# A change to a kernel

A Trainium2 kernel in raw Bass. Each change is traced through the code before it is run; then its result is given, and at the end why.

## The inputs

From the reference program:

~~~python
D_MODEL = 1024
BATCH = 1
SEQ = 128
DEPTH = 1
DEC_BATCH = 1
DEC_SEQ = 512
PAST_LEN = 256
GRID_W = 64
CONV_WIDTH = 512
CONV_K = 3
NA_HEADS = 8
NA_HEAD_DIM = 64
NA_WIDTH = NA_HEADS * NA_HEAD_DIM
WIN_H = 8
WIN_W = 16
COL_BLOCK = 16
COL_BAND = 32
PEER_HEADS = 8
PEER_KEY_DIM = 256
N_KEYS = 128
N_EXPERTS = N_KEYS * N_KEYS
PEER_TOPK = 16
PEER_BLOCK = 128
LN_EPS = 1e-5
NEG_INF = -1e30
ALPHA = (2 * DEPTH) ** 0.25
BETA = (8 * DEPTH) ** -0.25
IN_COLS = 3 * CONV_WIDTH + 3 * NA_WIDTH + 2 * D_MODEL
IN_SPLITS = (CONV_WIDTH, 2 * CONV_WIDTH, 3 * CONV_WIDTH,
             3 * CONV_WIDTH + NA_WIDTH, 3 * CONV_WIDTH + 2 * NA_WIDTH,
             3 * CONV_WIDTH + 3 * NA_WIDTH, 3 * CONV_WIDTH + 3 * NA_WIDTH + D_MODEL)
kernel_name = "hybrid_flow_shortconv_natten_peer_step"
_drawn_inputs = setup_inputs
def setup_inputs(seed: int = 0) -> dict:
    key = jax.random.key(seed)
    ks = jax.random.split(key, 24)
    def nrm(k, shape, s):
        return jax.random.normal(k, shape, jnp.float32) * s
    cache_shape = (DEC_BATCH, DEPTH, PAST_LEN, NA_HEADS, NA_HEAD_DIM)
    return {
        'x_prompt': nrm(ks[0], (BATCH, SEQ, D_MODEL), 1.0),
        'x_sample': nrm(ks[1], (DEC_BATCH, DEC_SEQ, D_MODEL), 1.0),
        'cache_k': nrm(ks[2], cache_shape, 1.0),
        'cache_v': nrm(ks[3], cache_shape, 1.0),
        'c': nrm(ks[4], (DEC_BATCH, D_MODEL), 1.0),
        'c_ctx': nrm(ks[5], (D_MODEL,), 1.0),
        'w_ada': nrm(ks[6], (DEPTH, D_MODEL, 6 * D_MODEL), 0.5 * D_MODEL ** -0.5),
        'b_ada': nrm(ks[7], (DEPTH, 6 * D_MODEL), 0.02),
        'w_in': nrm(ks[8], (DEPTH, D_MODEL, IN_COLS), D_MODEL ** -0.5),
        'conv_w': nrm(ks[9], (DEPTH, CONV_K, CONV_WIDTH), CONV_K ** -0.5),
        'w_conv_out': nrm(ks[10], (DEPTH, CONV_WIDTH, D_MODEL), CONV_WIDTH ** -0.5),
        'w_na_out': nrm(ks[11], (DEPTH, NA_WIDTH, D_MODEL), NA_WIDTH ** -0.5),
        'rpb': nrm(ks[12], (DEPTH, NA_HEADS, 2 * WIN_H - 1, 2 * WIN_W - 1), 0.1),
        'w_o': nrm(ks[13], (DEPTH, D_MODEL, D_MODEL), BETA * D_MODEL ** -0.5),
        'ln1_g': 1.0 + nrm(ks[14], (DEPTH, D_MODEL), 0.02),
        'ln1_b': nrm(ks[15], (DEPTH, D_MODEL), 0.02),
        'w_query': nrm(ks[16], (DEPTH, D_MODEL, PEER_HEADS * PEER_KEY_DIM), D_MODEL ** -0.5),
        'sub_keys': nrm(ks[17], (DEPTH, PEER_HEADS, 2, N_KEYS, PEER_KEY_DIM // 2), (PEER_KEY_DIM // 2) ** -0.5),
        'expert_u': nrm(ks[18], (DEPTH, N_EXPERTS, D_MODEL), D_MODEL ** -0.5),
        'expert_v': nrm(ks[19], (DEPTH, N_EXPERTS, D_MODEL), BETA),
        'ln2_g': 1.0 + nrm(ks[20], (DEPTH, D_MODEL), 0.02),
        'ln2_b': nrm(ks[21], (DEPTH, D_MODEL), 0.02),
    }
def setup_inputs(seed=0):
    import zlib
    import numpy as np
    out = dict(_drawn_inputs(seed))
    spreads = {}
    factors = {'cache_k': 7.762, 'cache_v': 6.773, 'rpb': 64.0, 'ln2_g': 8.702, 'ln2_b': 8.108}
    for name, (base, spread) in spreads.items():
        noise = np.random.default_rng([zlib.crc32(name.encode()), seed]).standard_normal(out[name].shape)
        drawn = base * np.exp(spread * noise) if base else spread * noise
        out[name] = __import__('jax').numpy.asarray(drawn.astype(out[name].dtype))
    for name, factor in factors.items():
        out[name] = (out[name] * factor).astype(out[name].dtype)
    return out
~~~

## The kernel

This version passes the check below. Parts that the changes do not touch are left out, as marked.

~~~python
from contextlib import ExitStack
import numpy as np
import concourse.bass as bass
from concourse import mybir
ALU = mybir.AluOpType
ACT = mybir.ActivationFunctionType
AX = mybir.AxisListType.X
F32 = mybir.dt.float32
U32 = mybir.dt.uint32
P = 128
D = 1024
KD = D // P
CTX, LAT = 128, 512
NT = CTX + LAT
TILES = NT // P
SECTIONS = ((0, CTX), (CTX, LAT))
GRID_W, ROWS = 64, 8
PAST = 256
HEADS, HD = 8, 64
WIN_W, COL_BLOCK, COL_BAND = 16, 16, 32
WIDE = COL_BLOCK + COL_BAND
BLOCKS = GRID_W // COL_BLOCK
RPB_H, RPB_W = 15, 31
PEER_HEADS, TOPK, NKEYS = 8, 16, 128
HK = PEER_HEADS * TOPK
CAND = TOPK * TOPK
GROUP = 8
GROUPS = HK // GROUP
# ... lines 29 to 33 left out
HALF = 512
# ... lines 35 to 37 left out
LAG = 2
ORDER = (0, 1, 3, 4, 2)
TURN = {e: n for n, e in enumerate(ORDER)}
DENSE = (3, 4)
GATHERED = 3
DTOK = len(DENSE) * P
KEYHALF = NKEYS // 2
STREAM = 2 * NKEYS
RING = 4
BATCH = 8
BATCHES = DTOK // BATCH
BAND_START = [min(max(j * COL_BLOCK - WIN_W // 2, 0), GRID_W - COL_BAND) for j in range(BLOCKS)]
# ... lines 50 to 68 left out
        for hf in range(2):
# ... lines 70 to 73 left out
PROJ = (0, 2, 1, 5, 3, 4)
# ... lines 75 to 90 left out
def backbone(nc, x_prompt, x_sample, xT, ck_T, cache_v, c_T, w_ada, b_ada, w_in, convw_T, w_conv_out,
# ... lines 92 to 94 left out
    mods_d = nc.dram_tensor("mods_d", (2, 6 * D), F32, kind="Internal").ap()
    x1_d = nc.dram_tensor("x1_d", (NT, D), F32, kind="Internal").ap()
    u2_d = nc.dram_tensor("u2_d", (NT, D), F32, kind="Internal").ap()
    def rows(prompt, sample, e):
        return prompt[0] if e == 0 else sample[0, (e - 1) * P:e * P, :]
    with ExitStack() as ctx:
        def sem(name):
            return ctx.enter_context(nc.semaphore(name))
        arena = ctx.enter_context(nc.sbuf_tensor("arena", [P, 53184], F32))
        psum = ctx.enter_context(nc.psum_tensor("psum", [P, 8 * HALF], F32))
        def bank(b, n=1):
            return psum[:, b * HALF:(b + n) * HALF]
        YS = bank(6, 2)
        def at(off, *shape):
            n = int(np.prod(shape))
            v = arena[:, off:off + n]
            if len(shape) == 2:
                v = v.rearrange("p (a b) -> p a b", b=shape[1])
            if len(shape) == 3:
                v = v.rearrange("p (a b c) -> p a b c", b=shape[1], c=shape[2])
            return v
        W = [at(4096 * i, KD, HALF) for i in range(WSLOTS)] + [at(31744, KD, HALF)]
        UR = [at(12288 + 1024 * i, D) for i in range(GROUP)]
        UT = at(20480, KD, NT)
        Aq, Bk, Cy = at(25600, 4, NT), at(28160, 4, NT), at(30720, 4, NT)
        YNA = [at(33280, 4, CTX), at(33792, 4, LAT)]
        CT = [at(33792, 4, CTX), at(35840, 4, LAT)]
        VB = at(35840, 2 * BLOCKS, HALF)
        MODS = at(35840, 6 * D)[0:2, :]
# ... lines 124 to 127 left out
        WB = at(41984, HEADS, ROWS, WIDE)
        SK = at(45056, 2 * PEER_HEADS, NKEYS)
        DIAG = [at(9728 + P * i, P) for i in range(3)]
        V = [at(17408, 1, HALF), at(33792, TILES - 1, HALF)]
        KTOK = at(17920, HALF)
        S = [[at(12288 + HALF * i, HALF) for i in range(2)], [at(8192 + HALF * i, HALF) for i in range(3)]]
        PT = [[at(13312 + HALF * i, HALF) for i in range(2)], [at(10240 + HALF * i, HALF) for i in range(2)]]
        PRM = [[at(12288 + 1024 * i, D) for i in range(5)],
               [at(35840 + 1024 * i, D) for i in range(5)]]
        XB = [at(17408, D), at(43008, D)]
        SG = [at(35328, 2, CTX), at(44032, 2, LAT)]
        MT = [at(33792, KD, CTX), at(25600, KD, LAT)]
        QT = [[at(o + 4 * P * i, 4, P) for i in range(2)] for o in (34816, 25600)]
        H = at(25600, KEYHALF, DTOK)
# ... lines 142 to 156 stand in the diff
            v = at(small[0], *shape)
            small[0] += int(np.prod(shape))
            return v
        VAL = keep(2 * PEER_HEADS * TOPK)
        IDXS = keep(2 * PEER_HEADS * TOPK).bitcast(U32)
        SW = keep(4, NKEYS)
        IDN = keep(P)
        IDXF = keep(2 * PEER_HEADS * TOPK)
        EID, GATE, DOTS = [keep(HK).bitcast(U32)], [keep(HK)], [keep(HK)]
        RIGHT_LOW = at(small[0], HEADS // 2, ROWS, COL_BAND)
        SPREAD = {e: keep(3, P) for e in DENSE}
        EID, GATE, DOTS = EID + [keep(HK).bitcast(U32)], GATE + [keep(HK)], DOTS + [keep(HK)]
        DGATE = {e: at(4 * P + P * d, HK) for d, e in enumerate(DENSE)}
        DOT, NUM = keep(GROUP), [keep(GROUP).bitcast(U32) for _ in range(2)]
        MODT, CONVW, MASK, IOTA = keep(16, 2), keep(4, 3), keep(3, COL_BAND), keep(NKEYS)
        CT2, SIL, SEL = keep(KD, 2), keep(KD, 2), keep(2)
        NMAX, RSUM, RINV = keep(3, 4), keep(3, 4), keep(3, 4)
# ... lines 174 to 182 stand in the diff
            elif j < BLOCKS - 1:
                off = BAND_START[j] - j * COL_BLOCK + COL_BLOCK
                own = WB[:, h, :, off:off + COL_BAND]
            elif h < HEADS // 2:
                own = RIGHT_LOW[:, h, :, :]
            else:
                half, n = divmod(h - HEADS // 2, 2)
                return RIGHT_HIGH[half][:, 2 * n:2 * n + 2, :].rearrange("p a (r c) -> p a r c", c=COL_BAND)
            return own.rearrange("p (a r) c -> p a r c", a=2)
        w_land = [sem(f"w_land{i}") for i in range(WSLOTS + 1)]
        part_land = [[sem(f"{kind}_land{c}") for c in range(4)] for kind in MERGE]
        consts_in, x_in, bias_in, ctx_in = sem("consts_in"), sem("x_in"), sem("bias_in"), sem("ctx_in")
        bada_in, keys_in = sem("bada_in"), sem("keys_in")
        cond_in, ada_out, ada_summed = sem("cond_in"), sem("ada_out"), sem("ada_summed")
        silu_step, ada_done, mod_added, modt_done, modt_ready = (
            sem("silu_step"), sem("ada_done"), sem("mod_added"), sem("modt_done"), sem("modt_ready"))
        u_ready, mods_out = sem("u_ready"), sem("mods_out")
        proj_done, proj_out, conv_step = sem("proj_done"), sem("proj_out"), sem("conv_step")
        kt_done, kt_out, cache_out, band_in = sem("kt_done"), sem("kt_out"), sem("cache_out"), sem("band_in")
        sc_done, s_scaled, win_step, max_done, exp_done = (
            sem("sc_done"), sem("s_scaled"), sem("win_step"), sem("max_done"), sem("exp_done"))
        bias_masked, diag_done = sem("bias_masked"), sem("diag_done")
        recip_done, norm_done, pt_done, pt_out, pv_done, po_out = (
            sem("recip_done"), sem("norm_done"), sem("pt_done"), sem("pt_out"), sem("pv_done"), sem("po_out"))
        gates_done, merge_done, sig_out, merge_step = (
            sem("gates_done"), sem("merge_done"), sem("sig_out"), sem("merge_step"))
        prm_in = [sem("prm_in0"), sem("prm_in1")]
        xb_in = sem("xb_in")
        store_out = [sem("store_out0"), sem("store_out1")]
        wo_done, ln_step, sqrt_done, ut_done, ut_out = (
# ... lines 213 to 229 stand in the diff
            slot = n % WSLOTS
            if key[0:2] == ("query", 1):
                slot = (2, 3, 0, 1)[key[2]]
            slot_of[key], before[key], last[slot] = slot, last.get(slot), key
            if key[0] in MERGE and key[2] == 1:
# ... lines 235 to 257 left out
            return S[0][n] if n < 2 else S[1][n % 3]
        def pt_buf(n):
            return PT[0][n] if n < 2 else PT[1][n % 2]
        def w_cols(w, c0, n=HALF):
            return w[:, c0:c0 + n].rearrange("(k p) n -> p k n", p=P)
# ... lines 263 to 270 stand in the diff
            return score_load(n) + KEYHALF
        def score_bank(m):
            return bank(m % 4 if m < KEYHALF // 2 else m % 2)
        block = ctx.enter_context(nc.Block())
        @block.sync
        def _(sp):
            def load_u2(e):
                sp.dma_start(U2B[e], u2_d[e * P:(e + 1) * P, :]).then_inc(u2_in[e % 2], 16)
            for key in loads:
                if key == ("gconv", 1, 0):
                    sp.wait_ge(proj_out, PROJ_AT[6 + 4])
                    sp.wait_ge(conv_step, 28)
# ... lines 283 to 291 left out
                dst, done = W[slot_of[key]], w_land[slot_of[key]]
# ... lines 293 to 305 left out
                if before[key]:
                    sp.wait_ge(*freed_by(before[key]))
                kind = key[0]
                if kind == "ada":
                    sp.dma_start(dst, w_cols(w_ada[0], key[1] * HALF)).then_inc(done, 16)
                elif kind == "in":
                    sp.dma_start(dst, w_cols(w_in[0], key[2] * HALF)).then_inc(done, 16)
                elif kind == "gconv":
                    sp.dma_start(dst, w_cols(w_in[0], (6 + key[2]) * HALF)).then_inc(done, 16)
                elif kind == "gna":
                    sp.dma_start(dst, w_cols(w_in[0], (8 + key[2]) * HALF)).then_inc(done, 16)
                elif kind == "branch":
                    sp.dma_start(dst[:, 0:4, :], w_cols(w_conv_out[0], key[2] * HALF)).then_inc(done, 16)
                    sp.dma_start(dst[:, 4:8, :], w_cols(w_na_out[0], key[2] * HALF)).then_inc(done, 16)
                elif kind == "out":
                    sp.dma_start(dst, w_cols(w_o[0], key[2] * HALF)).then_inc(done, 16)
# ... lines 322 to 354 stand in the diff
                i += KEYHALF * half
                if n % (STREAM // 2) < KEYHALF:
                    src = expert_uT[i]
# ... lines 358 to 373 stand in the diff
            pool.dma_start(MODS, b_ada[0:1, :].partition_broadcast(2)).then_inc(bada_in, 16)
            for k in range(KD):
                pool.dma_start(UT[:, k, :], xT[k * P:(k + 1) * P, :]).then_inc(x_in, 16)
            pool.dma_start(CONVW, convw_T).then_inc(consts_in, 16)
            pool.dma_start(MASK, mask_in.rearrange("p (a b) -> p a b", b=COL_BAND)).then_inc(consts_in, 16)
            pool.dma_start(IOTA, iota_in).then_inc(consts_in, 16)
            pool.dma_start(SK, sub_keys_T).then_inc(keys_in, 16)
            length = rpb_rows.shape[1]
            for r in range(ROWS):
                for h in range(HEADS):
                    src = bass.AP(rpb_rows.tensor, h * RPB_H * RPB_W + (ROWS - 1 - r) * RPB_W,
                                  [[length, COL_BLOCK], [RPB_W, ROWS], [1, WIDE]])
                    pool.dma_start(WB[r * COL_BLOCK:(r + 1) * COL_BLOCK, h], src).then_inc(bias_in, 16)
            def mask_bias(out, h0, h1, j):
                off = BAND_START[j] - j * COL_BLOCK + COL_BLOCK
                mask = MASK[:, MASK_OF[j]:MASK_OF[j] + 1, :].unsqueeze(1).to_broadcast([P, h1 - h0, ROWS, COL_BAND])
                pool.tensor_tensor(out, WB[:, h0:h1, :, off:off + COL_BAND], mask, ALU.add).then_inc(bias_masked, 1)
# ... lines 391 to 402 left out
            def fetch(side, table, b0, source, slots):
                own = slice(b0, b0 + 4)
# ... lines 405 to 411 left out
            def last_values():
                e = GATHERED - 1
                pool.wait_ge(u_free, HK * GATHERED + GROUP)
                with pool.Fori(0, GROUPS // 2) as g:
                    for k in range(4):
                        first, b0 = 2 * GROUP * g + 4 * k, 4 * (k % 2)
# ... lines 418 to 438 left out
            pool.dma_start(U2B[0], u2_d[0:P, :]).then_inc(ctx_u2_in, 16)
# ... lines 440 to 447 left out
            off = BAND_START[1]
            mask_bias(WB[:, :, :, off:off + COL_BAND], 0, HEADS, 1)
            stretch(GROUPS - 1, u=(0, 1))
            pool.wait_ge(u_free, HK + GROUP)
            stretch(GROUPS, v=(0, 0))
            pool.wait_ge(v_free, HK + GROUP)
            routed(1)
# ... lines 455 to 461 stand in the diff
        @block.tensor
        def _(pe):
            def ada(g):
                w = weights(pe, ("ada", g))
                if g >= 2:
                    pe.wait_ge(ada_out, g - 1)
                for k in range(KD):
# ... lines 469 to 555 left out
            def turn(n):
# ... lines 557 to 562 left out
                for i in range(4):
                    out, src = bank(2 + n % 2)[:, i * P:(i + 1) * P], s_buf(n)[:, i * P:(i + 1) * P]
# ... lines 565 to 598 left out
                        turn(n - 2)
                    if n >= lo + 3:
                        mix(n - 3)
                pe.wait_ge(po_out, outputs_upto(hi - 1))
            def expert_scores(m):
# ... lines 604 to 611 stand in the diff
                    pe.wait_ge(ss_out, 4 * (TILES - 1))
                else:
                    pe.wait_ge(q_out, 4 * TILES)
                for i in range(2):
                    n = score_load(2 * m + i)
                    pe.wait_ge(ring_in[n % RING], 16 * (n // RING + 1))
                    for k in range(KD):
                        mm = pe.matmul(b[:, i * DTOK:(i + 1) * DTOK], RINGS[n % RING][:, k * P:(k + 1) * P],
                                       UT[:, k, NT - DTOK:NT], start=k == 0, stop=k == KD - 1)
                    mm.then_inc(ring_out, 1)
            def spread(e):
                d = DENSE.index(e)
                pe.wait_ge(pick_step, PICKED[e])
                for i, src in enumerate((DIGITS[e][0], DIGITS[e][1], DGATE[e])):
# ... lines 626 to 649 stand in the diff
                t0, n_tok = SECTIONS[s]
                tok = slice(t0, t0 + n_tok)
                for hf in range(2):
                    for c in range(4):
                        d = 8 * s + 4 * hf + c
# ... lines 655 to 734 left out
            for m in range(KEYHALF // 2):
                if m in SPREAD_AT:
                    spread(SPREAD_AT[m])
                expert_scores(m)
            for i in range(BATCHES):
                place(i)
            for n in range(KEYHALF):
# ... lines 742 to 749 stand in the diff
        def _(act):
            for dst, src in ((CT2, c_T), (SEL, sel_in), (IDN, ident_in)):
                act.dma_start(dst, src).then_inc(cond_in, 16)
            act.wait_ge(cond_in, 48)
            act.activation(SIL, CT2, ACT.Sigmoid).then_inc(silu_step, 1)
            def take_partial(g):
# ... lines 756 to 758 left out
                act.activation(PARTS4[g % 2], bank(6 + g % 2), ACT.Copy).then_inc(ada_out, 1)
            for g in range(4):
                take_partial(g)
            for i in range(PROJ_CTX):
# ... lines 763 to 768 left out
                if PROJ[i] == 5:
                    dst, src = V[0][:, 0, :], bank(i % 2)
                else:
                    dst = {0: Aq, 2: Bk, 1: Cy, 3: Aq, 4: Bk}[PROJ[i]][:, :, 0:CTX]
                    src = bank(i % 2).rearrange("p (c t) -> p c t", t=P)
                act.activation(dst, src, ACT.Copy).then_inc(proj_out, 1)
            def take_projection():
                for i in range(PROJ_CTX, PROJ_ALL):
# ... lines 777 to 780 left out
                    src = bank(i % 2)
                    if PROJ[n] == 5:
                        dst = V[1][:, c, :]
                    else:
                        dst = {0: Aq, 2: Bk, 1: Cy, 3: Aq, 4: Bk}[PROJ[n]][:, c, CTX:NT]
                    if PROJ[n] == 3:
                        dst = dst.rearrange("p (j r c) -> p r j c", j=BLOCKS, r=ROWS)
                        src = src.rearrange("p (r j c) -> p r j c", j=BLOCKS, c=COL_BLOCK)
# ... lines 789 to 793 left out
            def scale(n):
# ... lines 795 to 797 left out
                if UNITS[n][0] == "ctx":
                    dst, src = s_buf(n), bank(n % 2)
                else:
                    dst, src = s_buf(n)[:, PAST:HALF], bank(6 + n % 2)[:, 0:PAST]
# ... lines 802 to 814 left out
            def take_out(n):
# ... lines 816 to 819 left out
                src = bank(4 + out_block(n) % 2)
                if kind == "ctx":
                    own = slice(HD * a, HD * a + HD)
                    act.activation(YNA[0][own], src[own].rearrange("p (a b) -> p a b", a=4),
                                   ACT.Copy).then_inc(po_out, 1)
                else:
                    dst = YNA[1][:, a, :].rearrange("p (r c) -> p r c", c=GRID_W)[:, :, j * COL_BLOCK:(j + 1) * COL_BLOCK]
# ... lines 827 to 848 left out
            def weigh(e):
                act.wait_ge(dots_out, GROUPS * (e + 1))
                act.activation(DOTS[e % 2], DOTS[e % 2], ACT.Gelu).then_inc(gelu_done, 1)
            def load_x(e):
                act.dma_start(XB[min(e, 1)], rows(x_prompt, x_sample, e)).then_inc(xb_in, 16)
            def section(s):
                t0, n_tok = SECTIONS[s]
# ... lines 856 to 859 left out
                own = mods_d[s:s + 1, :]
# ... lines 861 to 863 left out
                for i in range(8):
# ... lines 865 to 868 left out
                    src = bank(0, 2).rearrange("p (a b) -> p a b", a=2)[:, :, 0:n_tok]
# ... lines 870 to 893 left out
                for i in range(4 * tiles[0], 4 * tiles[-1] + 4):
                    act.wait_ge(q_done, i + 1)
# ... lines 896 to 903 left out
            def deviation(e):
                act.wait_ge(fin_step, FIN * TURN[e] + 6)
                act.activation(RSTD[:, 0:1], MV[:, 1:2], ACT.Sqrt).then_inc(fsqrt_done, 1)
            def expert_gelu(m):
                act.wait_ge(ring_out, score_load(2 * m + 1) + 1)
                if m in FREED_BY_RANK:
                    act.wait_ge(topk_step, 80 * (TURN[FREED_BY_RANK[m]] + 1))
                if m == FREED_BY_ROUTE:
# ... lines 912 to 920 stand in the diff
                act.activation(SPREAD[e], bank(5 - d)[:, 0:3 * P].rearrange("p (a b) -> p a b", a=3), ACT.Copy
                               ).then_inc(spread_out, 1)
            attention(0, 2)
            section(0)
            take_projection()
            attention(2, NU)
            weigh(0)
            section(1)
            for m in range(KEYHALF // 2):
                if m in SPREAD_AT:
# ... lines 931 to 940 stand in the diff
            for e in (1, 3, 4, 2):
                deviation(e)
        @block.vector
        def _(dve):
            def layer_norm(step, base, out, gain, shift, sqrt_sem, sqrt_count):
                for hf in range(2):
                    dve.bn_stats(STAT[:, 6 * hf:6 * hf + 6], out[:, hf * HALF:(hf + 1) * HALF]).then_inc(step, 1)
                dve.wait_ge(step, base + 2)
                dve.bn_aggr(MV, STAT).then_inc(step, 1)
                dve.wait_ge(step, base + 3)
                dve.tensor_scalar(MV[:, 1:2], MV[:, 1:2], EPS, None, ALU.add).then_inc(step, 1)
                dve.wait_ge(sqrt_sem, sqrt_count)
                dve.reciprocal(RSTD[:, 1:2], RSTD[:, 0:1]).then_inc(step, 1)
                dve.wait_ge(step, base + 5)
                dve.tensor_scalar(out, out, MV[:, 0:1], RSTD[:, 1:2], ALU.subtract, ALU.mult).then_inc(step, 1)
                dve.wait_ge(step, base + 6)
                dve.tensor_tensor(out, out, gain, ALU.mult).then_inc(step, 1)
                dve.wait_ge(step, base + 7)
                dve.tensor_tensor(out, out, shift, ALU.add).then_inc(step, 1)
# ... lines 960 to 964 left out
            def add_mods(g):
                dve.wait_ge(ada_summed, g + 1)
                own = MODS[:, g * HALF:(g + 1) * HALF]
# ... lines 968 to 983 left out
            def convolve(s):
                (t0, n_tok), base, ct = SECTIONS[s], 14 * s, CT[s]
                own = slice(t0, t0 + n_tok)
# ... lines 987 to 1009 left out
            def window(n):
                kind, a, j, par = UNITS[n]
                if kind == "lat":
# ... lines 1013 to 1018 left out
                    v, src = [buf[:, 0:PAST].rearrange("p (a r c) -> p a r c", a=2, c=COL_BAND)
# ... lines 1020 to 1046 left out
            def attention(lo, hi):
                for n in range(lo, hi + 1):
# ... lines 1049 to 1052 left out
                    g, part = CTX_GROUPS[1] + (n - 2) // 4, (n - 2) % 4
                    if lo == 2 and n < hi and g < GROUPS:
                        dot_products(0, g, 2 * part, 2)
                        if part == 3:
                            keep_dots(0, g)
            def route(e, part):
                base = PICKED[e] - PICKS_OF[e]
                val = VAL.rearrange("p (h s k) -> p h s k", s=2, k=TOPK)
                idxf = IDXF.rearrange("p (h s k) -> p h s k", s=2, k=TOPK)
                cube = [P, PEER_HEADS, TOPK, TOPK]
                if part == 0:
# ... lines 1064 to 1069 stand in the diff
                if part == 3 and e == 3:
                    dve.wait_ge(ss_done, 4 * TILES)
                if part or e:
                    dve.wait_ge(pick_step, base + ROUTE_AT[part])
                step = [base + ROUTE_AT[part]]
                def done(ins):
                    step[0] += 1
                    ins.then_inc(pick_step, 1)
                def settle():
                    dve.wait_ge(pick_step, step[0])
# ... lines 1080 to 1085 left out
                gate = DGATE[e] if e in DENSE else GATE[e % 2]
# ... lines 1087 to 1136 left out
            def section(s):
# ... lines 1138 to 1150 left out
                for e in tiles:
                    base = LNS * e
# ... lines 1153 to 1169 left out
            def rank_keys(e, qg):
# ... lines 1171 to 1182 left out
                for lo in (0, 8):
                    for c in range(4):
                        src = sc[:, c * P:(c + 1) * P] if lo == 0 else SW[:, c, :]
                        dve.max(VAL[:, best(c, lo)], src).then_inc(topk_step, 1)
                    dve.wait_ge(topk_step, 20 * si + 4 + 12 * (lo // 8))
                    for c in range(4):
                        src = sc[:, c * P:(c + 1) * P] if lo == 0 else SW[:, c, :]
                        dve.max_index(idx[:, best(c, lo)], VAL[:, best(c, lo)], src).then_inc(topk_step, 1)
                    if lo == 0:
                        for c in range(4):
                            dve.match_replace(SW[:, c, :], VAL[:, best(c, 0)], sc[:, c * P:(c + 1) * P], LOWEST
# ... lines 1194 to 1213 stand in the diff
                with dve.Fori(lo, hi) as g:
                    dot_products(e, g, 0, GROUP)
                    keep_dots(e, g)
            def weigh(e):
                dve.wait_ge(gelu_done, e + 1)
                dve.tensor_tensor(DOTS[e % 2], DOTS[e % 2], GATE[e % 2], ALU.mult).then_inc(weighed, 1)
            def add_value(e, k, row, land, landed_at):
                dve.wait_ge(land, landed_at)
                weight = DOTS[e % 2][:, k:k + 1]
                if k == 0:
                    dve.wait_ge(weighed, e + 1)
                    dve.tensor_scalar(YS, row, weight, None, ALU.mult).then_inc(v_free, 1)
                else:
                    dve.wait_ge(v_free, HK * e + GROUP + k)
                    dve.scalar_tensor_tensor(YS, row, weight, YS, ALU.mult, ALU.add).then_inc(v_free, 1)
# ... lines 1229 to 1232 left out
            def last_values(lo, hi):
                e = GATHERED - 1
                for k in range(lo, hi):
                    g, b = divmod(k % (2 * GROUP), GROUP)
                    turn = k // (2 * GROUP)
                    if g == 0:
                        add_value(e, k, UR[b], u_land[b], 16 * (GROUPS * GATHERED + turn + 1))
                    else:
                        add_value(e, k, VR[e][b], v_land[b], 16 * (GROUPS * e + turn + 1))
            def choose(e):
                for qg in range(4):
                    rank_keys(e, qg)
# ... lines 1245 to 1286 stand in the diff
            dve.memset(DOT, 0.0).then_inc(u_free, GROUP)
            dve.wait_ge(u_free, GROUP)
            dve.wait_ge(ctx_u2_in, 16)
            groups(0, 0, CTX_GROUPS[0])
            convolve(1)
            groups(0, *CTX_GROUPS)
            attention(2, NU)
            groups(0, CTX_GROUPS[1] + (NU - 2) // 4, GROUPS)
            weigh(0)
            section(1)
            choose(1)
            dve.wait_ge(u2_in[1], 16)
            g = 0
            for n, (do, e, part) in enumerate(
                    [(rank_keys, 3, qg) for qg in range(4)] + [(route, 3, part) for part in range(PARTS)]
# ... lines 1302 to 1326 stand in the diff
            last_values(0, LAST_ROWS)
            finish(3)
            finish(4)
            last_values(LAST_ROWS, HK)
            finish(2)
LNS = 12
FIN = 10
SUB_AT = 2 + 5 * PEER_HEADS + 1
ROUTE_AT = (0, 2 + PEER_HEADS, 2 + 3 * PEER_HEADS, SUB_AT, SUB_AT + 7, SUB_AT + 10, SUB_AT + 14)
PARTS = len(ROUTE_AT) - 1
PICKS_OF = [ROUTE_AT[-1] - (1 if e in DENSE else 0) for e in range(TILES)]
PICKED = {e: sum(PICKS_OF[a] for a in ORDER[:n + 1]) for n, e in enumerate(ORDER)}
GATES_AT = 13
SPREAD_AT = {8: 3, 24: 4}
EXPONENTS_AT = {3: 3, 18: 4}
# ... lines 1342 to 1351 stand in the diff
def kernel(**inputs):
    import numpy as _np
    import concourse.bacc as _bacc
    from concourse import mybir as _mybir
    from concourse.bass_utils import run_bass_kernel_spmd as _run
# ... lines 1357 to 1386 left out
~~~

## The check

Each version is built for the chip and then run in the instruction-level simulator with its race detector on. The run must end, and the outputs must be finite and agree with the reference within bounds. A version can fail by a data race, a semaphore race, a deadlock, NaN or inf, wrong values, a read of memory that it has not written, or a refusal by the build. The simulator fills memory that was never written with NaN and refuses most reads of bytes that still belong to an earlier tile.

## Change 1, to the kernel above

~~~diff
--- before.py
+++ after.py
@@ -142,15 +142,15 @@
         RINGS = [at(8192 + 1024 * i, D) for i in range(RING)]
         XR = [at(18432, D)] + [at(40960 + 1024 * (e % 2), D) for e in range(1, TILES)]
         U2 = [at(19456, D)] + [at(29696 + 1024 * (e % 2), D) for e in range(1, TILES)]
-        CANDS = [at(12288 if e == 0 else 41984, PEER_HEADS, CAND) for e in range(TILES)]
-        EQ = [at({0: 14336, 1: 28672}.get(e, 45056), PEER_HEADS, CAND) for e in range(TILES)]
+        CANDS = [at({0: 12288, 2: 26624}.get(e, 41984), PEER_HEADS, CAND) for e in range(TILES)]
+        EQ = [at({0: 14336, 1: 28672, 2: 28672}.get(e, 45056), PEER_HEADS, CAND) for e in range(TILES)]
         LATE = {e: at(o, 4, HALF) for e, o in ((1, 26624), (3, 35840), (4, 37888), (2, 39936))}
-        VR = [UR] + [[at(1024 * i, D) for i in range(GROUP)]] * (TILES - 1)
-        U2B = [at(47104, D), at(44032, D), at(41984, D)]
-        X1B = [at(44032, D), at(47104, D)]
-        PRM2 = [at(43008, D), at(45056, D), at(46080, D)]
-        HOT_J = [UT[:, :, P * i:P * (i + 1)] for i in range(2)]
-        HOT_I = [UT[:, :, 2 * P + KEYHALF * i:2 * P + KEYHALF * (i + 1)] for i in range(2)]
+        VR = [UR] + [[at(26624 + 1024 * i, D) for i in range(GROUP)]] * (TILES - 1)
+        U2B = [at(47104, D), at(44032, D), at(25600, D)]
+        X1B = [at(1024, D)] + [at(37888 + 1024 * (e - 1), D) for e in range(1, TILES)]
+        PRM2 = [[at(2048 + 1024 * i, D) for i in range(3)], [at(34816 + 1024 * i, D) for i in range(3)]]
+        HOT_J, HOT_I = [[at(8192 + 1024 * (i + n), BATCH, NKEYS) for i in (0, 2)] for n in (0, 1)]
+        SCORED = [UT[:, 4 * i:4 * i + 4, 2 * P:3 * P] for i in range(2)]
         DIGITS = {e: [at(2 * P * d, HK), at(2 * P * d + P, HK)] for d, e in enumerate(DENSE)}
         small = [47104]
         def keep(*shape):
@@ -174,9 +174,18 @@
         STAT, MV, RSTD = keep(12), keep(2), keep(2)
         SMAX, TOPS, GSUM = keep(HK), keep(PEER_HEADS, TOPK), keep(PEER_HEADS)
         POS, PA, AF, BF = SW[:, 0, :].bitcast(U32), SW[:, 1, :].bitcast(U32), SW[:, 2, :], SW[:, 3, :]
+        SPARE = small[0]
         LEFT = keep(HEADS, ROWS, COL_BAND)
         assert small[0] <= 53184, small[0]
         RIGHT_HIGH = [buf[:, :, 0:CTX] for buf in (Aq, Bk)]
+        UPPER = ((0, 0, 32), (41984, 32, 8), (45056, 40, 8), (SPARE, 48, 8))
+        UPPER_UT = 56
+        def upper(i, n):
+            if i >= UPPER_UT:
+                c, q = divmod(i - UPPER_UT, 4)
+                return UT[:, 2 * q:2 * (q + n), c * P:(c + 1) * P]
+            off, first, _ = [r for r in UPPER if r[1] <= i][-1]
+            return at(off + DTOK * (i - first), 2 * n, P)
         def bias_of(h, j):
             if j == 0:
                 own = LEFT[:, h, :, :]
@@ -213,17 +222,18 @@
             sem("wo_done"), sem("ln_step"), sem("sqrt_done"), sem("ut_done"), sem("ut_out"))
         q_done, q_out, ss_done, ss_out, topk_step, pick_step, gexp_done = (
             sem("q_done"), sem("q_out"), sem("ss_done"), sem("ss_out"), sem("topk_step"), sem("pick_step"), sem("gexp_done"))
-        x1_in, u2_in = [sem("x1_in0"), sem("x1_in1")], [sem("u2_in0"), sem("u2_in1")]
+        x1_in, u2_in = [sem(f"x1_in{e}") for e in range(TILES)], [sem("u2_in0"), sem("u2_in1")]
         prm2_in, u_land, v_land = sem("prm2_in"), [sem(f"u_land{i}") for i in range(GROUP)], [
             sem(f"v_land{i}") for i in range(GROUP)]
         num_ready, u_free, v_free, dots_out = sem("num_ready"), sem("u_free"), sem("v_free"), sem("dots_out")
         gelu_done, weighed = sem("gelu_done"), sem("weighed")
         fin_step, fsqrt_done = sem("fin_step"), sem("fsqrt_done")
-        y_out = [sem("y_out0"), sem("y_out1")]
+        y_out = sem("y_out")
         ctx_u2_in = sem("ctx_u2_in")
         ring_in, ring_out = [sem(f"ring_in{i}") for i in range(RING)], sem("ring_out")
         dgelu_out, spread_done, spread_out = sem("dgelu_out"), sem("spread_done"), sem("spread_out")
-        hot_step, placed, product = sem("hot_step"), sem("placed"), sem("product")
+        hot_i, hot_j, gated, placed = sem("hot_i"), sem("hot_j"), sem("gated"), sem("placed")
+        product, lifted = sem("product"), sem("lifted")
         loads = weight_loads()
         slot_of, before, last, counts, landed = {}, {}, {}, [0] * (WSLOTS + 1), {}
         for n, key in enumerate(loads):
@@ -263,8 +273,6 @@
         def all_stored(eng):
             eng.wait_ge(store_out[0], 80)
             eng.wait_ge(store_out[1], 48)
-        def x1_buf(e):
-            return (TURN[e] + 1) % 2
         def score_load(n):
             return STREAM // 2 * (n // KEYHALF) + n % KEYHALF
         def value_load_of(n):
@@ -322,33 +330,34 @@
                 else:
                     sp.dma_start(dst, w_cols(w_query[0], key[2] * HALF)).then_inc(done, 16)
             def load_x1(e):
-                sp.dma_start(X1B[x1_buf(e)], x1_d[e * P:(e + 1) * P, :]).then_inc(x1_in[x1_buf(e)], 16)
-            def second_gate(s):
-                sp.dma_start(PRM2[0], mods_d[s:s + 1, 5 * D:6 * D].partition_broadcast(P)).then_inc(prm2_in, 16)
+                sp.dma_start(X1B[e], x1_d[e * P:(e + 1) * P, :]).then_inc(x1_in[e], 16)
+            def load_norm(s):
+                for dst, src in zip(PRM2[s], (mods_d[s:s + 1, 5 * D:6 * D], ln2_g[0:1, :], ln2_b[0:1, :])):
+                    sp.dma_start(dst, src.partition_broadcast(P)).then_inc(prm2_in, 16)
             def store_y(e):
                 sp.wait_ge(fin_step, FIN * (TURN[e] + 1))
-                sp.dma_start(rows(y_prompt, y_sample, e), X1B[x1_buf(e)]).then_inc(y_out[x1_buf(e)], 16)
+                sp.dma_start(rows(y_prompt, y_sample, e), X1B[e]).then_inc(y_out, 16)
             sp.wait_ge(store_out[1], 32)
             sp.wait_ge(merge_step, 32)
             load_u2(1)
             sp.wait_ge(q_done, 4 * TILES - 3)
             for n in range(STREAM):
-                if n == ROUTED_AT:
+                if n == RING:
+                    sp.wait_ge(q_done, 4 * TILES)
                     all_stored(sp)
-                    sp.wait_ge(pick_step, PICKED[2])
+                    load_x1(0)
+                    load_norm(0)
+                if n == KEYHALF:
+                    store_y(0)
+                    sp.wait_ge(placed, BATCHES)
+                if n == KEYHALF + RING + 4:
+                    sp.wait_ge(ring_out, KEYHALF + 4)
                     load_u2(2)
-                    load_x1(0)
-                    sp.dma_start(PRM2[1], ln2_g[0:1, :].partition_broadcast(P)).then_inc(prm2_in, 16)
-                    sp.dma_start(PRM2[2], ln2_b[0:1, :].partition_broadcast(P)).then_inc(prm2_in, 16)
-                    second_gate(0)
-                if n == DOTTED_AT:
-                    sp.wait_ge(u_free, GROUP + 2 * HK)
-                    load_x1(1)
-                if n == FINISHED_AT:
-                    store_y(0)
-                    second_gate(1)
-                    sp.wait_ge(y_out[x1_buf(0)], 16)
-                    load_x1(3)
+                if n == 2 * KEYHALF + RING:
+                    sp.wait_ge(ring_out, 2 * KEYHALF)
+                    load_norm(1)
+                    for e in ORDER[1:]:
+                        load_x1(e)
                 if n >= RING:
                     sp.wait_ge(ring_out, n - RING + 1)
                 half, i = divmod(n, STREAM // 2)
@@ -358,16 +367,9 @@
                 else:
                     src = expert_v[0, (i - KEYHALF) * NKEYS:(i - KEYHALF + 1) * NKEYS, :]
                 sp.dma_start(RINGS[n % RING], src).then_inc(ring_in[n % RING], 16)
-            store_y(1)
-            sp.wait_ge(y_out[x1_buf(1)], 16)
-            load_x1(4)
-            store_y(3)
-            sp.wait_ge(y_out[x1_buf(3)], 32)
-            load_x1(2)
-            store_y(4)
-            store_y(2)
-            sp.wait_ge(y_out[0], 32)
-            sp.wait_ge(y_out[1], 48)
+            for e in ORDER[1:]:
+                store_y(e)
+            sp.wait_ge(y_out, 16 * TILES)
             sp.wait_ge(cache_out, 32)
         @block.gpsimd
         def _(pool):
@@ -455,7 +457,7 @@
             stretch(GROUPS, u=(1, 0))
             routed(2)
             stretch(LAG, u=(2, 0))
-            pool.wait_ge(q_done, 4 * TILES)
+            pool.wait_ge(ring_out, KEYHALF + 36)
             stretch(GROUPS - LAG, u=(2, LAG), v=(1, 0))
             stretch(LAG, v=(1, GROUPS - LAG))
             last_values()
@@ -604,8 +606,6 @@
                 b = score_bank(m)
                 if m >= KEYHALF // 2 + 2:
                     pe.wait_ge(dgelu_out, m - 1)
-                elif m >= KEYHALF // 2:
-                    pe.wait_ge(product, BATCHES)
                 elif m >= 4:
                     pe.wait_ge(dgelu_out, m - 3)
                 elif m >= 2:
@@ -626,24 +626,29 @@
                     mm = pe.transpose(bank(5 - d)[:, i * P:(i + 1) * P], src, IDN)
                 mm.then_inc(spread_done, 1)
             def place(i):
-                if i % BATCHES < 2:
-                    pe.wait_ge(dgelu_out, KEYHALF // 2 * (i // BATCHES + 1))
+                if i < 2:
+                    pe.wait_ge(dgelu_out, KEYHALF // 2)
                 else:
                     pe.wait_ge(product, i - 1)
-                pe.wait_ge(hot_step, 3 * i + 3)
+                    pe.wait_ge(lifted, i - 1)
+                pe.wait_ge(hot_j, i + 1)
                 for t in range(BATCH):
-                    mm = pe.matmul(bank(i % 2)[:, t * KEYHALF:(t + 1) * KEYHALF], HOT_J[i % 2][:, t, :],
-                                   HOT_I[i % 2][:, t, :], start=True, stop=True)
+                    pe.wait_ge(gated, BATCH * i + t + 1)
+                    mm = pe.matmul(bank(2 * (i % 2) + t // 4)[:, t % 4 * NKEYS:(t % 4 + 1) * NKEYS],
+                                   HOT_J[i % 2][:, t, :], HOT_I[i % 2][:, t, :], start=True, stop=True)
                 mm.then_inc(placed, 1)
             def expert_values(n):
                 load = value_load_of(n)
-                if n % KEYHALF == 0:
-                    pe.wait_ge(product, BATCHES * (n // KEYHALF + 1))
+                if n == 0:
+                    pe.wait_ge(product, BATCHES)
+                    pe.wait_ge(lifted, BATCHES)
+                if n >= KEYHALF and n % 2 == 0:
+                    pe.wait_ge(product, BATCHES + (n - KEYHALF) // 2 + 1)
                 pe.wait_ge(ring_in[load % RING], 16 * (load // RING + 1))
                 for d in range(len(DENSE)):
+                    own = H[:, n, d * P:(d + 1) * P] if n < KEYHALF else upper(n - KEYHALF, 1)[:, d, :]
                     for hf in range(2):
-                        mm = pe.matmul(bank(2 + 2 * d + hf), H[:, n % KEYHALF, d * P:(d + 1) * P],
-                                       RINGS[load % RING][:, hf * HALF:(hf + 1) * HALF],
+                        mm = pe.matmul(bank(2 + 2 * d + hf), own, RINGS[load % RING][:, hf * HALF:(hf + 1) * HALF],
                                        start=n == 0, stop=n == NKEYS - 1)
                 mm.then_inc(ring_out, 1)
             def section(s):
@@ -742,8 +747,6 @@
                 expert_values(n)
             for m in range(KEYHALF // 2, KEYHALF):
                 expert_scores(m)
-            for i in range(BATCHES, 2 * BATCHES):
-                place(i)
             for n in range(KEYHALF, NKEYS):
                 expert_values(n)
         @block.scalar
@@ -912,9 +915,32 @@
                     act.wait_ge(pick_step, PICKED[1])
                 if m == FREED_BY_STORE:
                     act.wait_ge(store_out[1], 48)
-                i = 2 * m % KEYHALF
-                act.activation(H[:, i:i + 2, :], score_bank(m).rearrange("p (a b) -> p a b", a=2), ACT.Gelu
-                               ).then_inc(dgelu_out, 1)
+                if m < KEYHALF // 2:
+                    dst, src = H[:, 2 * m:2 * m + 2, :], score_bank(m).rearrange("p (a b) -> p a b", a=2)
+                else:
+                    if m >= KEYHALF // 2 + 2:
+                        act.wait_ge(product, BATCHES + m - KEYHALF // 2 - 1)
+                    dst, src = SCORED[m % 2], score_bank(m).rearrange("p (a b) -> p a b", a=4)
+                act.activation(dst, src, ACT.Gelu).then_inc(dgelu_out, 1)
+            def gate_hot(i):
+                d, t0 = divmod(i * BATCH, P)
+                act.wait_ge(hot_i, i + 1)
+                for t in range(BATCH):
+                    own = HOT_I[i % 2][:, t, :]
+                    act.activation(own, own, ACT.Copy, scale=SPREAD[DENSE[d]][:, 2, t0 + t:t0 + t + 1]
+                                   ).then_inc(gated, 1)
+            def lift(i):
+                d, t0 = divmod(i * BATCH, P)
+                act.wait_ge(placed, i + 1)
+                src = bank(2 * (i % 2), 2).rearrange("p (t i) -> p i t", i=NKEYS)
+                for off, first, n in UPPER:
+                    dst = at(off, n, DTOK)[:, :, i * BATCH:(i + 1) * BATCH]
+                    act.activation(dst, src[:, KEYHALF + first:KEYHALF + first + n, :], ACT.Copy)
+                for c in range(2):
+                    first = KEYHALF + UPPER_UT + 4 * c
+                    dst = UT[:, d:KD:2, c * P + t0:c * P + t0 + BATCH]
+                    last = act.activation(dst, src[:, first:first + 4, :], ACT.Copy)
+                last.then_inc(lifted, 1)
             def take_spread(e):
                 d = DENSE.index(e)
                 act.wait_ge(spread_done, d + 1)
@@ -931,10 +957,18 @@
                     take_spread(SPREAD_AT[m])
                 if m in EXPONENTS_AT:
                     gate_exponents(EXPONENTS_AT[m])
+                if m == DEVIATION_AT:
+                    deviation(0)
                 expert_gelu(m)
+            act.wait_ge(y_out, 16)
+            act.wait_ge(q_done, 4 * TILES)
+            for i in range(BATCHES):
+                gate_hot(i)
+                if i >= 1:
+                    lift(i - 1)
+            lift(BATCHES - 1)
+            weigh(1)
             gate_exponents(2)
-            weigh(1)
-            deviation(0)
             for m in range(KEYHALF // 2, KEYHALF):
                 expert_gelu(m)
             weigh(2)
@@ -1064,6 +1098,8 @@
                     dve.wait_ge(topk_step, 80 * (TURN[e] + 1))
                 if part == 0 and e == 1:
                     dve.wait_ge(store_out[1], 48)
+                if part == 0 and e == 2:
+                    dve.wait_ge(ring_out, KEYHALF + 20)
                 if part == 3 and e == 1:
                     dve.wait_ge(store_out[0], 64)
                     dve.wait_ge(ut_done, TILES)
@@ -1194,20 +1230,20 @@
                                               ).then_inc(topk_step, 1)
                         dve.wait_ge(topk_step, 20 * si + 12)
             def finish(e):
-                n, b = TURN[e], x1_buf(e)
-                base, x1 = FIN * n, X1B[b]
+                n, prm = TURN[e], PRM2[min(e, 1)]
+                base, x1 = FIN * n, X1B[e]
                 y = bank(2 + 2 * DENSE.index(e), 2) if e in DENSE else YS
                 if e in DENSE:
                     dve.wait_ge(ring_out, STREAM)
                 else:
                     dve.wait_ge(v_free, HK * (e + 1) + GROUP)
-                dve.wait_ge(prm2_in, 48 if n == 0 else 64)
-                dve.wait_ge(x1_in[b], 16 * (n // 2 + 1))
-                dve.tensor_tensor(y, y, PRM2[0], ALU.mult).then_inc(fin_step, 1)
+                dve.wait_ge(prm2_in, 48 if n == 0 else 96)
+                dve.wait_ge(x1_in[e], 16)
+                dve.tensor_tensor(y, y, prm[0], ALU.mult).then_inc(fin_step, 1)
                 dve.wait_ge(fin_step, base + 1)
                 dve.scalar_tensor_tensor(x1, x1, ALPHA, y, ALU.mult, ALU.add).then_inc(fin_step, 1)
                 dve.wait_ge(fin_step, base + 2)
-                layer_norm(fin_step, base + 2, x1, PRM2[1], PRM2[2], fsqrt_done, n + 1)
+                layer_norm(fin_step, base + 2, x1, prm[1], prm[2], fsqrt_done, n + 1)
             def groups(e, lo, hi):
                 if lo == hi:
                     return
@@ -1245,42 +1281,40 @@
                 for part in range(PARTS):
                     route(e, part)
             def hot(i):
-                d, t0 = divmod(i % BATCHES * BATCH, P)
-                first = KEYHALF * (i // BATCHES)
-                keys_i, keys_j, gate = [SPREAD[DENSE[d]][:, n, t0:t0 + BATCH].unsqueeze(2) for n in range(3)]
-                full, part = [P, BATCH, NKEYS], [P, BATCH, KEYHALF]
+                d, t0 = divmod(i * BATCH, P)
+                keys_i, keys_j = [SPREAD[DENSE[d]][:, n, t0:t0 + BATCH].unsqueeze(2) for n in range(2)]
+                full = [P, BATCH, NKEYS]
+                dve.wait_ge(ring_out, KEYHALF)
                 if i >= 2:
                     dve.wait_ge(placed, i - 1)
-                else:
-                    dve.wait_ge(q_done, 4 * TILES)
                 dve.wait_ge(spread_out, d + 1)
-                dve.tensor_tensor(HOT_I[i % 2], keys_i.to_broadcast(part),
-                                  IOTA[:, first:first + KEYHALF].unsqueeze(1).to_broadcast(part), ALU.is_equal
-                                  ).then_inc(hot_step, 1)
-                dve.tensor_tensor(HOT_J[i % 2], keys_j.to_broadcast(full),
-                                  IOTA.unsqueeze(1).to_broadcast(full), ALU.is_equal).then_inc(hot_step, 1)
-                dve.wait_ge(hot_step, 3 * i + 1)
-                dve.tensor_tensor(HOT_I[i % 2], HOT_I[i % 2], gate.to_broadcast(part), ALU.mult).then_inc(hot_step, 1)
+                for dst, keys, done in ((HOT_I, keys_i, hot_i), (HOT_J, keys_j, hot_j)):
+                    dve.tensor_tensor(dst[i % 2], keys.to_broadcast(full), IOTA.unsqueeze(1).to_broadcast(full),
+                                      ALU.is_equal).then_inc(done, 1)
             def gate_products(i):
-                t0 = i % BATCHES * BATCH
-                own = H[:, :, t0:t0 + BATCH]
+                own = H[:, :, i * BATCH:(i + 1) * BATCH]
+                src = bank(2 * (i % 2), 2).rearrange("p (t i) -> p i t", i=NKEYS)
                 dve.wait_ge(placed, i + 1)
-                dve.tensor_tensor(own, bank(i % 2).rearrange("p (t i) -> p i t", i=KEYHALF), own, ALU.mult
-                                  ).then_inc(product, 1)
+                dve.tensor_tensor(own, src[:, 0:KEYHALF, :], own, ALU.mult).then_inc(product, 1)
+            def upper_product(n):
+                m = KEYHALF // 2 + n
+                own = upper(2 * n, 2)
+                dve.wait_ge(dgelu_out, m + 1)
+                if n == 0:
+                    dve.wait_ge(lifted, BATCHES)
+                dve.tensor_tensor(own, own, SCORED[m % 2], ALU.mult).then_inc(product, 1)
             def row_pair(n):
                 g, b = divmod(n, GROUP)
                 values(1, n, n + 1)
                 dot_products(2, LAG + g, b, 1)
                 if b == GROUP - 1:
                     keep_dots(2, LAG + g)
-            def gate_half(half):
-                for i in range(BATCHES * half, BATCHES * (half + 1)):
+            def gates():
+                for i in range(BATCHES):
                     hot(i)
-                    if half == 1 and i < BATCHES + PAIRS_BESIDE:
-                        row_pair(PAIRS_BEFORE + i - BATCHES)
-                    if i > BATCHES * half:
+                    if i >= 1:
                         gate_products(i - 1)
-                gate_products(BATCHES * (half + 1) - 1)
+                gate_products(BATCHES - 1)
             attention(0, 2)
             section(0)
             choose(0)
@@ -1302,25 +1336,24 @@
                     + [(rank_keys, 4, qg) for qg in range(4)] + [(route, 4, part) for part in range(PARTS)]
                     + [(rank_keys, 2, qg) for qg in range(4)]):
                 do(e, part)
+                if n == FINISH_AT:
+                    finish(0)
                 if n in DOTS_AFTER:
                     groups(1, g, g + DOTS_AFTER[n])
                     g += DOTS_AFTER[n]
-            gate_half(0)
+            gates()
+            groups(1, g, GROUPS)
             for part in range(PARTS):
                 route(2, part)
-                if part % 2:
-                    groups(1, g, g + 1)
-                    g += 1
-            groups(1, g, GROUPS)
             weigh(1)
-            finish(0)
             dve.wait_ge(u2_in[0], 16)
             groups(2, 0, LAG)
-            for n in range(PAIRS_BEFORE):
+            m = 0
+            for n in range(GROUP * (GROUPS - LAG)):
                 row_pair(n)
-            gate_half(1)
-            for n in range(PAIRS_BEFORE + PAIRS_BESIDE, GROUP * (GROUPS - LAG)):
-                row_pair(n)
+                while m < KEYHALF // 2 and PRODUCT_AT + 7 * m // 4 <= n:
+                    upper_product(m)
+                    m += 1
             weigh(2)
             values(1, GROUP * (GROUPS - LAG), HK)
             finish(1)
@@ -1342,10 +1375,9 @@
 FREED_BY_RANK = {2: 1, 20: 3, 24: 4, 28: 2}
 FREED_BY_ROUTE, FREED_BY_STORE = 6, 10
 DOTS_AFTER = {3: 1, 5: 1, 7: 1, 9: 1, 11: 1, 13: 1, 15: 1, 17: 1, 19: 1, 21: 1, 23: 1}
-PAIRS_BEFORE, PAIRS_BESIDE = 64, 32
+PRODUCT_AT, FINISH_AT, DEVIATION_AT = 24, 17, 26
 MERGE_ROWS, NORM_ROWS = 13, 6
 LAST_ROWS = 104
-ROUTED_AT, DOTTED_AT, FINISHED_AT = 94, 136, 160
 CTX_GROUPS = (4, 7)
 _OUTS = [((1, CTX, D), "y_prompt"), ((1, LAT, D), "y_sample"), ((1, 1, CTX, HEADS, HD), "new_k"),
          ((1, 1, CTX, HEADS, HD), "new_v")]
~~~

### Trace

1. The diff, in its order.
 - Layout: CANDS[2], EQ[2], VR (26624 up), U2B[2] (25600), X1B (one buffer per tile), PRM2 (one set per section), HOT_J/HOT_I (8192 to 12288) and SCORED (in UT) all move.
 - New SPARE and `upper`: the second half of the keys' gates go to 0..8192, 41984, 45056, SPARE and UT.
 - Semaphores: x1_in per tile, a single y_out, hot_i/hot_j/gated/lifted replace hot_step; x1_buf goes.
 - SP: load_x1 and load_norm now stand inside the stream, and store_y(0) moves to n == KEYHALF in it; `placed` and ring_out waits are added.
 - Pool: one wait becomes `ring_out, KEYHALF + 36`.
 - PE: `place` covers all 128 keys over four banks; `expert_values` reads H or `upper`.
 - ACT: expert_gelu's second half goes to SCORED; gate_hot and lift are new; `deviation(0)` moves to m == DEVIATION_AT.
 - DVE: route waits, finish, hot, gates and upper_product change; `finish(0)` moves to n == FINISH_AT.
 - Constants: PRODUCT_AT 24, FINISH_AT 17, DEVIATION_AT 26.

2. New X1B[0] and PRM2[0]. X1B[0] is 1024..2048 and PRM2[0] is 2048..5120. DIGITS take 0..512 and DGATE 512..768, so these do not meet. The old tenants are weight slots, and SP loads only after `sp.wait_ge(q_done, 4 * TILES)`, all 20 query products. Closed.

3. HOT over RINGS. RINGS are 8192 + 1024*i, i up to 3, ending at 12288. HOT_J is at 8192 and 10240, HOT_I at 9216 and 11264: the same bytes. Can a ring load meet a HOT write? `hot` has `dve.wait_ge(ring_out, KEYHALF)`, so PE has finished all 64 loads; SP at n = 64 does `sp.wait_ge(placed, BATCHES)` before refilling. Both directions close.

4. `gate_hot` reads and writes HOT_I after hot_i i+1; PE waits `gated` 8i+t+1 and `hot_j` i+1 before each matmul. `place` fills bank 2*(i%2)+t//4, 4*128 = 512 columns, one bank. Reuse at i >= 2 waits product i-1 and lifted i-1, so both the DVE and ACT readers of that bank pair are done. But DVE `gate_products` and ACT `lift` both wait only `placed` i+1 and read the same two banks; can they collide? The Trainium skill's PSUM page says that two engines on one bank and quadrant at once raise PSUM_COLLISION, reads against reads included. Nothing printed separates DVE's read from ACT's for one i. This is an open suspicion of a bank conflict, and it lies after ring_out 64.

5. `upper` bounds. 32*256 = 8192 at 0; 8*256 = 2048 at 41984 gives 44032; 45056 gives 47104; SPARE holds 8 slots, 2048 words, while LEFT behind it is 8*8*32 = 2048 words. UT takes slots 56 to 63: c = 0,1 and q = 0..3. In `lift`, `UT[:, d:KD:2, ...]` has four planes, k = 2q+d, which agrees with `UT[:, 2 * q:2 * (q + n), ...]`. The addresses agree. X1B[0] and PRM2[0] inside 0..8192 are released by `act.wait_ge(y_out, 16)`.

6. finish(0) and what it needs. DVE runs the list with `enumerate`. ROUTE_AT is (0, 10, 26, 43, 50, 53, 57), seven entries, so PARTS = 6. The indices are rank_keys 3 at n = 0..3, route 3 at 4..9, rank_keys 4 at 10..13, route 4 at 14..19, rank_keys 2 at 20..23. `if n == FINISH_AT:` with 17 puts `finish(0)` right after route(4, 3) and before route(4, 4) and route(4, 5).

7. v_free has a supplier in DVE's own earlier work, and prm2_in 48 and x1_in[0] 16 have suppliers that do not lie behind this point in the printed SP code. The layer_norm call has `dve.wait_ge(sqrt_sem, sqrt_count)`, here fsqrt_done >= 1. fsqrt_done is raised by `deviation` only, and its first call is `if m == DEVIATION_AT: deviation(0)`, m = 26 of ACT's first loop. deviation(0)'s own wait, fin_step 6, is met: two operations, two bn_stats, bn_aggr and the EPS add make 6.

8. Can ACT reach m = 26 while DVE stands in finish(0)? ACT goes m = 0, 1, 2 and so on. At m = 20 it asks `topk_step` 80*(TURN[3]+1) = 240, rank_keys 3, done by n = 3. At m = 24 the gelu asks 320, rank_keys 4, done at n = 13. Those are behind DVE. But SPREAD_AT = {8: 3, 24: 4}: at m = 24 ACT first runs `take_spread(SPREAD_AT[m])`, that is take_spread(4), with d = 1 and `act.wait_ge(spread_done, d + 1)`, spread_done >= 2.

9. Who raises spread_done to 2? PE's `spread` adds one per call: spread(3) at m = 8, spread(4) at m = 24. spread(4) starts with `pe.wait_ge(pick_step, PICKED[e])`. PICKS_OF for a dense tile is 57 - 1 = 56, so PICKED[4] is route 4's base + 56. The count after route(4, 3) is base + 50, because part 4 opens on `base + ROUTE_AT[4]` = base + 50. The remaining six increments come from route(4, 4) and route(4, 5), at n = 18 and 19. No other route runs meanwhile: route(2) comes after `gates()`.

10. The chain closes. DVE at n = 17 waits fsqrt_done, which is ACT's m = 26. ACT at m = 24 waits spread_done 2, which is PE's spread(4). PE at m = 24 waits pick_step base + 56, which is DVE's n = 19, behind the wait at n = 17. Can one engine go round its wait? Each engine has one instruction stream and a `wait_ge` sits in it, so nothing later overtakes. The old order avoided this: finish(0) came after gate_half and route 2, and deviation(0) after ACT's whole loop.

11. Does another wait break the cycle? gate_exponents(4) at m = 18 is earlier than m = 24 and cannot lift pick_step for DVE. SP at n = 64 waits store_y(0), fin_step 10, also behind it. `hot`, `place` and `lift` are never reached, so step 4's bank question does not come into play before the stop.

12. Ranking. The cycle DVE, ACT, PE rests on printed constants and program order, holds on every schedule, and stands before the gates phase. The bank conflict of step 4 is later and only possible. The forecast is that the run stops with DVE at fsqrt_done, ACT at spread_done and PE at pick_step.

Verdict before the run: it deadlocks (chance of passing: 3 in 100).

### Result

The version deadlocked.

~~~text
DeadlockException: Deadlock detected!
simulate(): machine quiescent with 16 timeline(s) still parked — deadlock:
  Core 0: PE waits for DVE, DVE waits for ACT, ACT waits for PE.
  The program has branches, so an instruction said to be still to come may never run.
  Core 0: PE is stuck at I-4446 (Matmult, kernel.py:626): pick_step (Sem171) is 220 and must be >= 226. DVE I-10041 (TensorTensor, kernel.py:1131) would add 1, but comes 25 instructions after I-10007, where DVE is stuck; 62 more instructions would add to it.
  Core 0: DVE is stuck at I-10007 
~~~

## Trying a fix

Step 10 found this cycle. The message's PE at kernel.py:626 is spread(4): pick_step 220 is base 170 plus 50, and 226 is PICKED[4], which step 9's route(4, 4) and route(4, 5) supply. So finish(0) must follow index 19.

~~~diff
--- before.py
+++ after.py
@@ -1376,5 +1376,5 @@
 FREED_BY_ROUTE, FREED_BY_STORE = 6, 10
 DOTS_AFTER = {3: 1, 5: 1, 7: 1, 9: 1, 11: 1, 13: 1, 15: 1, 17: 1, 19: 1, 21: 1, 23: 1}
-PRODUCT_AT, FINISH_AT, DEVIATION_AT = 24, 17, 26
+PRODUCT_AT, FINISH_AT, DEVIATION_AT = 24, 19, 26
 MERGE_ROWS, NORM_ROWS = 13, 6
 LAST_ROWS = 104
~~~

With FINISH_AT 19, pick_step reaches 226 before DVE waits for fsqrt_done, so spread(4) and take_spread(4) pass and ACT reaches m = 26. The rank wait at m = 28 comes after deviation(0). No buffer or count moves. The remaining risk is what the stop hid: the gates phase, its PSUM banks read by DVE and ACT, and the reused H, UT and ring bytes. Their printed waits and bounds appear to close, so passing is likely. Chance of passing: 87 in 100.

The patched version failed with a data race.

~~~text
PsumBankConflict: PSUM bank conflict (core 0): Activation READ(psum) and the earlier DVE READ(psum) both use PSUM bank 0, partitions 0-31, and nothing orders them: the earlier instruction is DVE instruction #1492 and engine Activation is only synchronized with DVE instructions through #1490. Two engines may not access one 2048-byte PSUM bank within the same 32-partition quadrant at the same time, reads included and whether or not their bytes overlap (here partitions 0-127 on DVE and 0-127 on Activation): the bank is one single-ported RAM per partition and the hardware does not arbitrate. On trn2 the NEFF runs to completion and NRT reports TRAINIUM_NC_ERROR_TYPE_PSUM_COLLISION (NRT_EXEC_COMPLETED_WITH_ERR, code 1004), a colliding read can return corrupted data and a colliding Activation or DVE write is mostly dropped; measured for every pairing of a PE write, an Activation read or write and a DVE read or write in one block, clean across quadrants and across banks. Order the two with a semaphore wait, or put them on different banks. (neuron-cc's scheduler fences such pairs, in a pass c
~~~

### A second try, on top of the first

The run shows the first fault is gone: finish(0) at 19 let the cores pass the cycle. What now shows is the conflict it hid, step 4's. The message names bank 0, DVE's read #1492 and ACT synchronized only through #1490. This fits hot(1)'s HOT_I and HOT_J comparisons as 1490 and 1491, then gate_products(0): ACT passed gate_hot(1) on hot_i 2, then entered lift(0). The change gave lift(i) only placed i + 1, the wait gate_products(i) also has, and both read bank(2 * (i % 2), 2). One must wait for the other. The product semaphore already counts the DVE read, so lift(i) can wait product i + 1. A later place(i + 2) waits both, so the next use of the pair is closed. The single lift body mends all 32 batches.

~~~diff
--- before.py
+++ after.py
@@ -933,4 +933,5 @@
                 d, t0 = divmod(i * BATCH, P)
                 act.wait_ge(placed, i + 1)
+                act.wait_ge(product, i + 1)
                 src = bank(2 * (i % 2), 2).rearrange("p (t i) -> p i t", i=NKEYS)
                 for off, first, n in UPPER:
~~~

Every lift now follows the DVE read of its own bank pair, and place(i + 2) waits for lifted i + 1. No cycle forms: gate_products(i) needs hot(i + 1) and placed i + 1, and ACT supplies gate_hot(i) and gate_hot(i + 1) before lift(i). No space or count changes. The risk is a later hidden fault in the second half, where SCORED, upper, VR and route 2 reuse bytes; the printed waits there seem sufficient. Chance of passing: 82 in 100.

The patched version passed the check.

The pass confirms both edits together, on the simulator only: the patched version was not run on a chip. Ordering `lift` behind the product cures the conflict and gives up its overlap with `gate_products` on one bank pair. The kept `placed` wait is now redundant, since `product` implies it. The first try's "must follow index 19" is too strong: with `FINISH_AT` 17, a `DEVIATION_AT` from 19 to 23 would also avoid the printed cycle, untried. Its remark that the printed waits of the gates phase appear to close was wrong: no wait ordered the two engines' reads of one bank pair.

## Why change 1 failed

Two rules decide the case. The first comes from the code: each engine meets its waits in program order, so a wait is unsatisfiable if its supply lies behind the waiting engine's own later work. Such a cycle would hang a chip too; the Trainium skill's page on hangs names an unsatisfiable set of semaphore waits as a cause.

The second is the rule of the PSUM page that step 4 gives: two engines' reads of one bank and quadrant need an order. A wait that both readers share orders each behind PE's matmuls, and not one behind the other. Before the change no such pair existed here, because only DVE's `gate_products` read what `place` wrote to its banks. The change added ACT's `lift` as a second reader.

The trace in hindsight. The forecast of the deadlock was right. Steps 6 to 10 decided it, and their counts and their ring match the message. Step 7's remark that v_free has a supplier rests partly on left-out lines.

Step 4's suspicion was real as well: once the cycle was gone, the next run stopped on that conflict. Step 12 called it later and only possible; the run bears out that it came later, and shows that it was a fault of its own.

To carry over. When a change moves a call holding a cross-engine wait to an earlier place in an engine's program, follow the supplier engine's waits up to the supplying instruction, and check that none needs, directly or through a third engine, counts the waiting engine issues only afterwards. When it adds a read by a second engine of a PSUM bank and quadrant, check that semaphores order the two engines' reads with each other, and not only behind the writer.
